# A change to a kernel

A Trainium2 kernel in raw Bass. Each change is traced through the code before it is run; then its result is given, and at the end why.

## The inputs

From the reference program:

~~~python
D_MODEL = 1024
BATCH = 1
SEQ = 256
DEPTH = 2
D_FF = 2816
RWKV_HEADS = 8
RWKV_HEAD_DIM = 64
RWKV_WIDTH = RWKV_HEADS * RWKV_HEAD_DIM
RWKV_DECAY_RANK = 32
RWKV_A_RANK = 32
RWKV_GATE_RANK = 96
MLSTM_HEADS = 4
MLSTM_HEAD_DIM = 128
MLSTM_WIDTH = MLSTM_HEADS * MLSTM_HEAD_DIM
MLSTM_CONV = 4
MLSTM_CHUNK = 128
RWKV_COLS = 3 * RWKV_WIDTH + RWKV_DECAY_RANK + RWKV_A_RANK + RWKV_GATE_RANK
MLSTM_COLS = 4 * MLSTM_WIDTH + 2 * MLSTM_HEADS
GATE_COLS = 2 * D_MODEL
N_IN = RWKV_COLS + MLSTM_COLS + GATE_COLS
RMS_EPS = 1e-6
RWKV_GN_EPS = 64e-5
MLSTM_NORM_EPS = 1e-5
L2_EPS = 1e-12
kernel_name = 'hybrid_rwkv7_mlstm_macaron_adaln'
~~~

The reference program's inputs, by name, type and shape:

~~~text
x: float32 [1, 256, 1024]
c: float32 [1, 1024]
ada_w: float32 [2, 1024, 9216]
ada_b: float32 [2, 9216]
norm_g: float32 [2, 3, 1024]
ffn_w_in: float32 [2, 2, 1024, 5632]
ffn_w_out: float32 [2, 2, 2816, 1024]
mix_w_in: float32 [2, 1024, 5800]
rwkv_mu: float32 [2, 1696]
rwkv_w0: float32 [2, 512]
rwkv_w_up: float32 [2, 32, 512]
rwkv_a0: float32 [2, 512]
rwkv_a_up: float32 [2, 32, 512]
rwkv_g_up: float32 [2, 96, 512]
rwkv_k_k: float32 [2, 512]
rwkv_k_a: float32 [2, 512]
rwkv_r_k: float32 [2, 8, 64]
rwkv_ln_g: float32 [2, 512]
rwkv_ln_b: float32 [2, 512]
mlstm_conv_w: float32 [2, 4, 1024]
mlstm_conv_b: float32 [2, 1024]
mlstm_gate_b: float32 [2, 8]
mlstm_ln_g: float32 [2, 512]
branch_w_rwkv: float32 [2, 512, 1024]
branch_w_mlstm: float32 [2, 512, 1024]
mix_w_out: float32 [2, 1024, 1024]
final_g: float32 [1024]
~~~

## The kernel

This version passes the check below. Parts that the changes do not touch are left out, as marked.

~~~python
from contextlib import ExitStack
import numpy as np
import concourse.bass as bass
from concourse import mybir
F32 = mybir.dt.float32
ALU = mybir.AluOpType
ACT = mybir.ActivationFunctionType
AXX = mybir.AxisListType.X
P = 128
D = 1024
KT = D // P
T = 256
TT = T // P
# ... lines 14 to 19 left out
SLOT = 3 * D
FULLS = 8
END_BANKS = (1, 2, 3, 7)
RW = 512
# ... lines 24 to 30 left out
C_IF = C_O + 512
C_GR = C_IF + 8
C_GM = C_GR + D
PROJ = [
# ... lines 35 to 37 left out
    [(384, 128, 0), (1024, 256, 128)],
    [(1280, 256, 0), (C_Q, 128, 256)],
    [(C_Q + 128, 384, 0)],
    [(C_K, 384, 0)],
    [(C_K + 384, 128, 0), (C_V, 256, 128)],
    [(C_V + 256, 256, 0), (C_O, 128, 256)],
    [(C_O + 128, 384, 0)],
]
WIDE = [max(at + w for _, w, at in block) for block in PROJ]
N_PROJ = len(PROJ)
U_GATES = NC + N_PROJ
U_BRANCH = U_GATES + KT
U_OUT = U_BRANCH + 4
# ... lines 51 to 57 stand in the diff
    last, places, held, had = [-1] * RING_CELLS, [], [], []
    def oldest(size, withheld):
        starts = [c for c in range(0, RING_CELLS, size) if not set(range(c, c + size)) & withheld]
        return min(starts, key=lambda c: max(last[c:c + size]))
    withheld = set()
    for u in range(DEPTH * USES):
        if u % USES == HELD_FROM:
            c = oldest(3, set())
            held.append(c)
            had.append(max(last[c:c + 3]))
            withheld = set(range(c, c + 3))
        if u % USES == HELD_TO:
            withheld = set()
# ... lines 71 to 76 left out
PAIRS = (("k 1", 2, 0, (2, 0), (2, 128)), ("q 1", 0, 1, (5, 128), (5, 256)), ("mk 0", 2, 0, (6, 0), (6, 128)),
         ("mk 1", 0, 1, (6, 256), (7, 0)),
# ... lines 79 to 82 left out
    i, at = PAIR_NAMES.index(label), 2 if buffers else 1
# ... lines 84 to 120 left out
    before, done = 0.0, []
# ... lines 122 to 136 left out
class Steps:
    def __init__(self, name, numbers, sem):
        self.name, self.sem = name, sem
        self.known = numbers.get(name)
        self.numbers = numbers
        self.count = 0
        self.layer = None
        self.labels = {}
    def step(self, label=None, layer=None):
        self.count += 1
        if label is not None:
            key = (self.layer if layer is None else layer, label)
            assert key not in self.labels, key
            self.labels[key] = self.count
        return self.sem, 1
    def close(self):
        self.numbers[self.name] = self.labels
    def at(self, l, label):
        if self.known is None:
            return self.sem, 1
        return self.sem, self.known[(l, label)]
    def last(self, l=None):
        return self.sem, self.count
def trunk(nc, numbers, x_in, c_in, ada_w, ada_b, norm_g, ffn_w_in, ffn_w_out, mix_w_in, rwkv_mu, rwkv_w0,
          rwkv_w_up, rwkv_a0, rwkv_a_up, rwkv_g_up, rwkv_k_k, rwkv_k_a, rwkv_r_k, rwkv_ln_g, rwkv_ln_b,
          conv_w, conv_b, gate_b, mlstm_ln_g, branch_r, branch_m, w_out, final_g, out):
    with ExitStack() as ctx:
        def sb(name, shape):
            return ctx.enter_context(nc.sbuf_tensor(name, shape, F32))
        def sem(name):
            return ctx.enter_context(nc.semaphore(name))
        def view(flat, *shape):
            names = "abcd"[:len(shape)]
            return flat.rearrange("p (" + " ".join(names) + ") -> p " + " ".join(names),
                                  **dict(zip(names, shape)))
        x = sb("x", [P, KT, T])
        xn = sb("xn", [P, TT, D])
        hT = sb("hT", [P, KT, T])
# ... lines 175 to 181 left out
        gate_c = sb("gate_c", [P, KT])
        shift_c = sb("shift_c", [P, KT])
        scale_c = sb("scale_c", [P, KT])
        cond = sb("cond", [P, KT])
        final_c = sb("final_c", [P, KT])
        ahead_c = sb("ahead_c", [P, 3])
        rs = sb("rs", [P, T])
        rstd = sb("rstd", [P, TT])
# ... lines 190 to 196 left out
        up_g = sb("up_g", [96, RW])
# ... lines 198 to 212 left out
        low_g = sb("low_g", [96, T])
# ... lines 214 to 239 left out
        def group_set(flat):
            return (view(flat[:, 0:1024], 2, TT, 2, P), view(flat[:, 1024:1536], 2, T),
# ... lines 242 to 244 left out
        v_tm = carve(4, TT, P)
        b_tm = carve(4, TT, P)
        region = taken[0]
        k_tm = carve(4, TT, P)
# ... lines 249 to 259 left out
        v_aug = carve(TT, NH, 129)
# ... lines 261 to 266 left out
        mrb = carve(16, 64)
        o64 = carve(16, 32)
        mk = carve(16, P)
# ... lines 270 to 274 left out
        uz = carve(16, P)
        h_s = carve(12, 64)
        qt = view(set_0[:, 1024:2048], 8, P)
# ... lines 278 to 280 left out
        y_squares = view(mrb.rearrange("p a b -> p (a b)"), 2, 8, 64)
# ... lines 282 to 284 left out
        final_diag = view(raw[:, :, :].rearrange("p a b -> p (a b)")[:, 0:D], KT, P)
        scaled = view(arena[:, 0:KT * (T + 1)], KT, T + 1)
        quarters = view(xn[:, :, :].rearrange("p a b -> p (a b)"), 2, 4, 2, P)
        in_sums = view(ada_stage[:, :, :, :].rearrange("p a b c -> p (a b c)"), 2, 4, 4, P)
        in_t_sums = [view(flat, 4, P) for flat in (ada_acc[:, 0, :], ada_acc[:, 1, :], ada_turn[:, :], arena[:, 15616:16128])]
        in_parts = view(xn[:, 1, 0:5 * P], 5, P)
        gate_parts = view(xn[:, 0, 0:4 * P], 4, P)
        shift_tmp = view(xn[:, 0, 0:512], 2, T)
        y_tmp = layer_sets[0][0][2]
        branch_gates = view(ada_stage[:, :, :, :].rearrange("p a b c -> p (a b c)"), KT, 2, T)
        merged = view(xn[:, :, :].rearrange("p a b -> p (a b)"), KT, T)
        yn_r = xn[:, :, 0:512]
        yn_m = xn[:, :, 512:1024]
        ps = ctx.enter_context(nc.psum_tensor("ps", [P, 8, 512], F32))
        def quad(b):
            return view(ps[:, b, :], 4, P)
        def duo(b):
# ... lines 302 to 307 stand in the diff
        ada_done = sem("ada_done")
        c_full = sem("c_full")
        x_full = sem("x_full")
        g_full = sem("g_full")
        params_full = sem("params_full")
        stored = sem("stored")
        gu_ready = sem("gu_ready")
        sil_ready = sem("sil_ready")
        hid_ready = sem("hid_ready")
        w_summed = sem("w_summed")
        t_summed = sem("t_summed")
        h_summed = sem("h_summed")
        x_products = sem("x_products")
        z_products = sem("z_products")
        x_copied = sem("x_copied")
        z_copied = sem("z_copied")
        parts_ready = sem("parts_ready")
        PE = Steps("pe_done", numbers, sem("pe_done"))
        DV = Steps("dve_done", numbers, sem("dve_done"))
        AC = Steps("act_done", numbers, sem("act_done"))
        PO = Steps("pool_done", numbers, sem("pool_done"))
        def slot(l, use, size=SLOT):
            at = 1024 * RING[l * USES + use][0]
            return ring[:, at:at + size]
        def full_of(l, use):
            return slot_full[(l * USES + use) % FULLS]
        def t_sums_done(l, name):
            return 4 * (1 + [(None, "start"), (0, "mixer"), (0, "half 1"), (1, "mixer")].index((l, name)))
        def landed(l, use):
            u = l * USES + use
            return full_of(l, use), 16 * sum(FILL[n % USES] for n in range(u % FULLS, u + 1, FULLS))
        def tile_weights(l, place):
            b, at = place
            return view(slot(l, NC + b, 8 * WIDE[b]), 8, WIDE[b])[:, :, at:at + P]
        def pair_weights(l, label):
            _, _, _, top, bottom = PAIRS[PAIR_NAMES.index(label)]
            if bottom is None:
                w = view(slot(l, U_GATES + top, 2048), 2, 8, P)
                return w[:, 0], w[:, 1]
            return tile_weights(l, top), tile_weights(l, bottom)
        def gate_blocks(l, ct):
            flat = slot(l, U_GATES + ct)
# ... lines 350 to 365 left out
        def up_weights(l, half, p):
            return view(slot(l, up_use(half, p), 4096), 8, 2, 2 * P)
        def down_weights(l, half, p):
            return view(slot(l, down_use(half, p), 2048), 2, 2, 4, P)
        def steps_before(l, half):
            return (2 * l + half) * STEPS
        def first_rows(col, n):
            return ada_w[0, n * 512:n * 512 + 512, col:col + BLOCK].rearrange("(k p) n -> p k n", p=P)
        def unit_rows(l, col, n):
            return ada_w[l, n * 256:n * 256 + 256, col:col + WIDE_BLOCK].rearrange("(k p) n -> p k n", p=P)
        def wide_stage(v):
            return view(ada_stage[:, v % 2].rearrange("p a b -> p (a b)"), 2, WIDE_BLOCK)
        def t_hid_done(l, half, p):
            batch = next(n for n, (_, end) in enumerate(T_BATCHES) if p < end)
            return 4 * ((2 * l + half) * len(T_BATCHES) + batch + 1)
# ... lines 381 to 386 stand in the diff
                if before >= 0:
                    sp.wait_ge(slot_free, before + 1)
                waited[0] = max(waited[0], before + 1)
                assert u < FULLS or waited[0] >= u - FULLS + 1, u
            def ffn(l, half):
                win = ffn_w_in[l:l + 1, half, :, :].rearrange("a (k p) (g n) -> p (a k) g n", p=P, g=2)
                for p in range(PAIRS_FF):
                    use, col = up_use(half, p), 2 * P * p
                    room(l, use)
                    rows = slice(KT // 2 if l == half == p == 0 else 0, KT)
                    for g in range(2):
                        sp.dma_start(up_weights(l, half, p)[:, rows, g, :], win[:, rows, g, col:col + 2 * P])\
                          .then_inc(full_of(l, use), 16)
                for p in range(PAIRS_FF):
                    use, row = down_use(half, p), 2 * P * p
                    room(l, use)
                    sp.dma_start(view(slot(l, use, 2048), 2, D),
                                 ffn_w_out[l:l + 1, half, row:row + 2 * P, :].rearrange("a (c p) n -> p (a c) n", p=P))\
                      .then_inc(full_of(l, use), 16)
            sp.dma_start(rows_c[:, :], c_in.rearrange("a (k p) -> (a k) p", p=P)).then_inc(c_full, 16)
            sp.dma_start(xn[:, :, :], x_in.rearrange("b (t p) d -> p (b t) d", p=P)).then_inc(x_full, 16)
            for u in (4, 5, 2, 3, 6, 7):
                sp.dma_start(ada_first[:, u - 2], first_rows(u // 2 * BLOCK, u % 2))\
                  .then_inc(first_full[u - 2], 16)
                if u == 5:
                    win = ffn_w_in[0:1, 0, :, :].rearrange("a (k p) (g n) -> p (a k) g n", p=P, g=2)
                    for g in range(2):
                        sp.dma_start(up_weights(0, 0, 0)[:, 0:KT // 2, g, :], win[:, 0:KT // 2, g, 0:2 * P])\
                          .then_inc(half_full, 16)
            for l in range(DEPTH):
                ll = bass.ds(l, 1)
                ffn(l, 0)
                win = mix_w_in[ll, :, :].rearrange("a (k p) n -> p (a k) n", p=P)
                for b, pieces in enumerate(PROJ):
                    use = NC + b
                    room(l, use)
                    dst = view(slot(l, use, 8 * WIDE[b]), 8, WIDE[b])
# ... lines 424 to 444 stand in the diff
                    sp.dma_start(view(slot(l, use, 2048), 8, 256),
                                 w_out[ll, :, n * 256:n * 256 + 256].rearrange("a (k p) n -> p (a k) n", p=P))\
                      .then_inc(full_of(l, use), 16)
                ffn(l, 1)
            for t in range(TT):
                for n in range(2):
                    sp.wait_ge(*(AC if n else DV).at("end", f"out {t} {n}"))
                    sp.dma_start(out[0, t * P:t * P + P, n * 512:n * 512 + 512], xn[:, t, n * 512:n * 512 + 512])\
                      .then_inc(stored, 16)
            sp.wait_ge(stored, TT * 2 * 16)
        @block.gpsimd
        def _(po):
# ... lines 457 to 469 left out
            for n, value in enumerate((RMS_EPS, GN_EPS, ML_EPS, float(np.log(2.0 ** 8)))):
# ... lines 471 to 496 left out
            def of_chunks(tile):
                for c in range(2):
                    po.wait_ge(*PO.last(None))
                    rows = slice(64 * c, 64 * c + 64)
                    po.tensor_copy(tile[rows, :], full[rows, rows]).then_inc(*PO.step())
            def of_blocks(tile):
                for r in range(4):
                    po.wait_ge(*PO.last(None))
                    rows = slice(32 * r, 32 * r + 32)
                    po.tensor_copy(tile[rows, :], full[rows, rows]).then_inc(*PO.step())
            full = y_r[:, 0, 0:P]
            for n, first in enumerate((0, 1, 0)):
# ... lines 509 to 512 left out
            for n, size in enumerate((16, 32)):
# ... lines 514 to 520 left out
            for l in range(DEPTH):
                for half in range(2):
# ... lines 523 to 526 left out
                    for n, (layer, col) in enumerate(ada_blocks(l, half)):
                        for h in range(UNITS):
# ... lines 529 to 534 left out
                            po.dma_start(wide_stage(v), unit_rows(layer, col, h)).then_inc(ada_full[v % 2], 16)
            PO.close()
        @block.scalar
        def _(ac):
            def act(out_, in_, func, label=None, **kw):
                nc.scalar.activation(out_, in_, func, **kw).then_inc(*AC.step(label))
            def scaled_ahead(l, name):
                for k in range(KT):
# ... lines 543 to 562 left out
            def ffn(l, half, before):
                nc.scalar.preload_act_table(ACT.Silu)
                for s in range(STEPS):
# ... lines 566 to 573 left out
                    if s == 0 and before[1] != "start":
# ... lines 575 to 577 left out
                        continue
                    if s == 1 and before[1] != "start":
# ... lines 580 to 582 left out
                        continue
                    if s < 2:
                        ac.wait_ge(gu_ready, n + 1)
                        nc.scalar.activation(sil[:, s, :], ps[:, 4 + s, 0:256], ACT.Silu).then_inc(sil_ready, 1)
                        continue
                    i, (bank_x, _, bank_z), part = pairs_before(l, half, p), up_banks(p), parts[p % 2]
                    ac.wait_ge(x_products, 3 * i + 1)
                    nc.scalar.activation(part[:, 0, :], ps[:, bank_x, 0:256], ACT.Copy).then_inc(x_copied, 1)
# ... lines 591 to 593 left out
                    nc.scalar.activation(part[:, 1, :], ps[:, bank_x, 0:256], ACT.Copy).then_inc(x_copied, 1)
                    ac.wait_ge(z_products, 2 * i + 1)
                    nc.scalar.activation(part[:, 2, :], ps[:, bank_z, 0:256], ACT.Copy).then_inc(z_copied, 1)
                    ac.wait_ge(x_products, 3 * i + 3)
                    nc.scalar.activation(part[:, 3, :], ps[:, bank_x, 0:256], ACT.Copy).then_inc(x_copied, 1)
# ... lines 599 to 604 left out
            def params_of(l, first=0, end=N_PARAM_DMAS):
                def rows(src):
                    return src.rearrange("a (r p) -> (a r) p", p=P)
                ll = slice(l, l + 1)
                params = (
                    (rows_a[R_ADA:R_ADA + 72, :], rows(ada_b[ll, :])),
                    (rows_a[R_NORM:R_NORM + 24, :], norm_g[ll, :, :].rearrange("a n (r p) -> (a n r) p", p=P)),
                    (rows_b[RB_MU:RB_MU + 12, :], rows(rwkv_mu[ll, 0:C_WA])),
                    (rows_b[RB_MUWA:RB_MUWA + 1, 0:64], rwkv_mu[ll, C_WA:C_G]),
                    (rows_b[RB_MUG:RB_MUG + 1, 0:96], rwkv_mu[ll, C_G:C_Q]),
                    (rows_b[RB_W0:RB_W0 + 4, :], rows(rwkv_w0[ll, :])),
                    (rows_b[RB_A0:RB_A0 + 4, :], rows(rwkv_a0[ll, :])),
                    (rows_b[RB_KK:RB_KK + 4, :], rows(rwkv_k_k[ll, :])),
                    (rows_b[RB_KA:RB_KA + 4, :], rows(rwkv_k_a[ll, :])),
                    (rows_b[RB_RK:RB_RK + 4, :], rwkv_r_k[ll, :, :].rearrange("a (r h) n -> (a r) (h n)", h=2)),
                    (rows_b[RB_LNG:RB_LNG + 4, :], rows(rwkv_ln_g[ll, :])),
                    (rows_b[RB_LNB:RB_LNB + 4, :], rows(rwkv_ln_b[ll, :])),
                    (rows_b[RB_CW:RB_CW + 32, :], conv_w[ll, :, :].rearrange("a w (r p) -> (a w r) p", p=P)),
                    (rows_b[RB_CB:RB_CB + 8, :], rows(conv_b[ll, :])),
                    (rows_b[RB_MLG:RB_MLG + 4, :], rows(mlstm_ln_g[ll, :])),
                    (rows_b[RB_BI:RB_BI + 1, 64:68], gate_b[ll, 0:4]),
                    (rows_b[RB_BI:RB_BI + 1, 96:100], gate_b[ll, 4:8]),
                    (up_wa[0:32, :], rwkv_w_up[ll, :, :].rearrange("a r n -> (a r) n")),
                    (up_wa[32:64, :], rwkv_a_up[ll, :, :].rearrange("a r n -> (a r) n")),
                    (up_g[:, :], rwkv_g_up[ll, :, :].rearrange("a r n -> (a r) n")),
# ... lines 630 to 633 left out
            for t in range(TT):
# ... lines 635 to 648 left out
            for l in range(DEPTH):
# ... lines 650 to 655 left out
                def raw_tiles(first, bank, label):
                    ac.wait_ge(*PE.at(l, label))
                    act(raw[:, first:first + 2, 1:T + 1], duo(bank), ACT.Copy, label)
                def conv_tiles(first, bank, label):
                    ac.wait_ge(*PE.at(l, label))
                    act(conv_in[:, first:first + 2, 3:T + 3], duo(bank), ACT.Copy, label)
# ... lines 662 to 673 left out
                def sigmoids(g):
                    ac.wait_ge(*PE.at(l, f"up w {g}"))
                    ac.wait_ge(*PE.at(l, f"up {g}"))
                    for n, (dst, rows) in enumerate(((sw, RB_W0), (aa, RB_A0))):
                        for q in range(2):
                            p = 2 * g + q
                            act(dst[:, q, :], duo(6 + n)[:, q, :], ACT.Sigmoid, f"sigmoids {g}" if n and q else None,
# ... lines 681 to 698 left out
                ac.wait_ge(*PE.at(l, "low rank"))
                act(raw_wa[:, 1:T + 1], ps[0:100, 1, 0:256], ACT.Identity, "low rank w",
                    bias=par_b[0:100, RB_BI:RB_BI + 1])
                act(raw_g[:, 1:T + 1], ps[0:96, 1, 256:512], ACT.Copy, "low rank")
                ac.wait_ge(*PE.at(l, "k 0"))
                act(raw[:, 5, 1:T + 1], duo(0)[:, 1, :], ACT.Copy, "k 0")
# ... lines 705 to 721 left out
                ac.wait_ge(*DV.at(l, "low rank shifted"))
                act(low_wa[0:32, :], low_wa[0:32, :], ACT.Tanh, "tanh")
                act(low_g[:, :], low_g[:, :], ACT.Sigmoid, "low g")
# ... lines 725 to 734 left out
                first_of("mk 0")
                first_of("mk 1")
# ... lines 737 to 741 left out
                act(sig_o[:, 0:2, :], duo(0), ACT.Sigmoid, "o 0")
# ... lines 743 to 746 left out
                for b in range(2):
                    ac.wait_ge(*PE.at(l, f"state {b}"))
                    act(c_aug[:, 2 * b:2 * b + 2, :], duo(4 + b)[:, :, 0:129], ACT.Copy, f"state {b}")
                ac.wait_ge(*PE.at(l, "o 1"))
                act(sig_o[:, 2:4, :], duo(1), ACT.Sigmoid, "o 1")
# ... lines 752 to 758 left out
                def turned(name):
                    ac.wait_ge(*PE.at(l, f"turned {name}"))
                    dst = {"v": v_tm, "b": b_tm, "k": k_tm}[name].rearrange("p q t c -> p (q t) c")
# ... lines 762 to 801 left out
                for n, bank in ((0, 3), (1, 2)):
                    ac.wait_ge(*PE.at(l, f"uz {n}"))
                    act(uz[:, 8 * n:8 * n + 8:2, :], quad(bank), ACT.Copy, f"uz {n}")
# ... lines 805 to 834 left out
            act(rstd[:, :], ps[:, 0, 0:TT], ACT.Sqrt, "root", scale=1.0 / D, bias=eps[:, 0:1])
            ac.wait_ge(*DV.at("end", "rstd"))
            for t in range(TT):
# ... lines 838 to 841 left out
        def _(dv):
# ... lines 843 to 882 left out
            def modulated(l, name):
# ... lines 884 to 886 left out
                for b in range(1, 4):
                    two, k = slice(2 * b, 2 * b + 2), 2 * b + 1
# ... lines 889 to 894 left out
            def squares(l, name):
                for b in range(2):
                    two = slice(2 * b, 2 * b + 2)
# ... lines 898 to 914 left out
            def ffn_up(l, half, before):
                for s in range(STEPS):
# ... lines 917 to 947 left out
                    V.tensor_tensor(part[:, 1, :], part[:, 1, :], ps[:, bank_z, 0:256], ALU.add).then_inc(parts_ready, 1)
# ... lines 949 to 958 left out
                    V.tensor_tensor(dst[:, :, P:T], part[:, 1, :].rearrange("p (c n) -> p c n", c=2),
                                    part[:, 2, :].rearrange("p (c n) -> p c n", c=2), ALU.mult).then_inc(hid_ready, 1)
# ... lines 961 to 1164 left out
            for l in range(DEPTH):
# ... lines 1166 to 1345 left out
                dv.wait_ge(*AC.at(l, "low rank"))
# ... lines 1347 to 1438 left out
                def power(label):
                    dv.wait_ge(*PE.at(l, label))
                    for g in (1, 0):
                        part = px[:, 1, 8 * g:8 * g + 8]
# ... lines 1443 to 1498 left out
                dv.wait_ge(*PE.at(l, "mrb"))
# ... lines 1500 to 1503 left out
                for n, bank in ((0, 1), (1, 0)):
                    dv.wait_ge(*PE.at(l, f"uz {n}"))
# ... lines 1506 to 1513 left out
                dv.wait_ge(*PE.at(l, "qt"))
# ... lines 1515 to 1557 left out
                for j in range(4):
                    part = branch_gates[:, 2 * j:2 * j + 2, 1, :]
# ... lines 1560 to 1563 left out
                for j in range(4):
                    two = slice(2 * j, 2 * j + 2)
                    part = branch_gates[:, two, 0, :]
# ... lines 1567 to 1618 left out
        def _(pe):
            def mm(out_, lhsT, rhs, start=True, stop=True, **kw):
                return nc.tensor.matmul(out_, lhsT, rhs, start=start, stop=stop, **kw)
# ... lines 1622 to 1660 left out
            def ffn(l, half, name, before):
# ... lines 1662 to 1728 left out
                def down_product(number, p):
# ... lines 1730 to 1741 left out
                    for i in range(4):
                        last = mm(quad(bank)[:, i, :], a[:, i, :], b, start=(p == i == 0),
                                  stop=(p == PAIRS_FF - 1), skip_group_check=True)
# ... lines 1745 to 1779 left out
            for t in range(TT):
                for k in range(KT):
# ... lines 1782 to 1793 left out
            def row_columns(n, at):
                pe.wait_ge(*AC.at(None, f"row {n}"))
                for i in range(4):
                    last = mm(ps[:, 3, at + i:at + i + 1], xn[0:1, n, i * P:i * P + P], ident[0:1, 0:1],
                              start=(i == 0), skip_group_check=True)
                return last
            def first_halves(s, halves=(0, 1)):
                w = up_weights(0, 0, 0)
                for g in halves:
                    for k in range(KT // 2):
                        if s == g == 0:
                            hT_ready(None, "start", k)
                        mm(duo(4 + s)[:, g, :], w[:, k, g, s * P:s * P + P], hT[:, k, :], start=(g == k == 0),
                           stop=False, skip_group_check=True)
            pe.wait_ge(*AC.at(None, "cond"))
            pe.wait_ge(*AC.at(None, "x 1 1"))
            ada_row(0, 0, KT).then_inc(*PE.step("row 0"))
# ... lines 1811 to 1825 left out
            for l in range(DEPTH):
# ... lines 1827 to 1830 left out
                def block_of(b):
                    use = NC + b
                    pe.wait_ge(*landed(l, use))
                    return view(slot(l, use, 8 * WIDE[b]), 8, WIDE[b])
                def product(out_, w, cols, tokens=None, after=False):
                    for k in range(KT):
                        if after:
                            hT_ready(l, "half 0", k)
                        if tokens is None:
                            last = mm(out_, w[:, k, cols], hT[:, k, :], start=(k == 0), stop=(k == KT - 1))
                        else:
                            last = mm(out_, hT[:, k, tokens], w[:, k, cols], start=(k == 0), stop=(k == KT - 1))
# ... lines 1843 to 1846 left out
                def tile(bank, n, w, at, rows=P, label=None, after=False):
                    last = product(ps[0:rows, bank, n * 256:n * 256 + 256], w, slice(at, at + rows), after=after)
# ... lines 1849 to 1882 left out
                def gates(place):
                    x11, x12, x21, x22 = (lambda j, k=k, t=t: hT[:, k + j, t:t + P] for k in (0, 4) for t in (0, P))
                    t1, t2, t3, t4 = (lambda j, t=t: t[:, j, :] for t in in_t_sums)
                    both = view(ps[:, 6:8, :].rearrange("p a b -> p (a b)"), 8, P)
                    for ct, n in gate_sevenths(place):
                        a11, s4, s3, a22, s1, s2 = gate_blocks(l, ct)
                        a12 = s4
                        if n == 0:
                            pe.wait_ge(*landed(l, U_GATES + ct))
                            pe.wait_ge(*DV.at(l, f"gates {ct - 1} bank read" if ct > 2 else "num read"))
                        elif n == 3:
                            pe.wait_ge(*DV.at(l, f"s3 gates {ct}"))
                        elif n == 4:
                            pe.wait_ge(*DV.at(l, f"s2 gates {ct}"))
                            if ct > 2:
                                pe.wait_ge(*DV.at(l, f"gates {ct - 1}"))
                        elif n == 6:
                            pe.wait_ge(*DV.at(l, f"s4 gates {ct}"))
                        at, w, x_ = ((0, a11, x11), (1, a12, x21), (3, a22, t4), (2, s3, t3), (4, s2, t2), (5, s1, t1),
                                     (6, s4, x22))[n]
                        for j in range(4):
                            last = mm(both[:, at, :], w[:, j, :], x_(j), start=(j == 0), stop=(j == 3))
                            if j == 0 and owed[0]:
                                last.then_inc(slot_free, 1)
                                owed[0] = False
                        if n == 1:
                            last.then_inc(*PE.step(f"gates {ct} a12"))
                        elif n == 3:
                            last.then_inc(*PE.step(f"gates {ct} bank"))
                        elif n == 6:
                            last.then_inc(*PE.step(f"gates {ct}"))
                            owed[0] = True
                def r_up(g):
                    for q in range(2):
                        p = 2 * g + q
                        for n, rows in enumerate((slice(0, 32), slice(32, 64))):
                            last = mm(duo(6 + n)[:, q, :], up_wa[rows, p * P:p * P + P], low_wa[rows, :])
# ... lines 1920 to 1940 left out
                tile(1, 1, w, 128, rows=96, label="low rank")
                tile(0, 1, w, 224, label="k 0")
                owed[0] = True
                pe.wait_ge(*AC.at(l, "low rank w"))
                pe.wait_ge(*DV.at(l, "proj 0"))
                for bank, rows in ((5, slice(64, 68)), (4, slice(96, 100))):
# ... lines 1947 to 1954 left out
                pe.wait_ge(*DV.at(l, "low rank shifted"))
# ... lines 1956 to 1959 left out
                pe.wait_ge(*AC.at(l, "low rank"))
# ... lines 1961 to 1984 left out
                pair("mk 0")
# ... lines 1986 to 1988 left out
                pair("mk 1")
                owed[0] = True
                w = block_of(7)
                pe.wait_ge(*DV.at(l, "mk 0"))
                def values(half, at, *tiles):
                    for t in tiles:
                        last = product(ps[:, 2 + t, half * 256:half * 256 + 256], w, slice(at, at + 256),
                                       slice(t * P, t * P + P))
# ... lines 1997 to 2004 left out
                for h in range(NH):
                    rows = slice(32 * h, 32 * h + 32)
# ... lines 2007 to 2010 left out
                for n, (row, c) in enumerate(((c_, 0), (c_, 1), (en, 0), (en, 1), (wi, 0))):
# ... lines 2012 to 2014 left out
                pe.wait_ge(*DV.at(l, "mk 1"))
# ... lines 2016 to 2035 left out
                for h in range(NH):
                    if h % 2 == 0:
                        pe.wait_ge(*DV.at(l, f"weights {h // 2}"))
                    last = mm(duo(4 + h // 2)[:, h % 2, 0:129], wk[:, h, :], v_aug[:, 0, h, :])
# ... lines 2040 to 2059 left out
                chunks = [slice(64 * c, 64 * c + 64) for c in range(2)]
                def turned_heads():
                    pe.wait_ge(*DV.at(l, "m normed"))
                    for h in range(NH):
                        for c in range(2):
                            last = turn(duo(4 + h // 2)[:, h % 2, c * P:c * P + P], yn_m[:, c, h * P:h * P + P])
                        if h % 2:
                            last.then_inc(*PE.step(f"y_m {h // 2}"))
                heads = [(q, t, h, slice(64 * h, 64 * h + 64)) for q in range(4) for t in range(TT) for h in range(2)]
                quarter = [slice(32 * r, 32 * r + 32) for r in range(4)]
                def home(c, h):
                    return chunks[(c + h) % 2]
                def turned(name):
                    source = {"v": lambda q, t: raw[:, 8 + q, 1 + t * P:1 + t * P + P],
                              "b": lambda q, t: sets[q // 2][3][:, 0, q % 2, t * P:t * P + P],
                              "k": lambda q, t: sets[q // 2][3][:, 1, q % 2, t * P:t * P + P]}[name]
                    for q in range(4):
                        for t in range(TT):
                            at = 64 * (2 * q + t)
                            for h, hh in enumerate(chunks):
                                last = nc.tensor.transpose(ps[:, h, at:at + 64], source(q, t)[hh], ident[hh, hh])
# ... lines 2081 to 2095 left out
                for q, t, h, hh in heads:
                    ar, bt, kt, hats = sets[q // 2]
                    at = 64 * (2 * q + t)
                    for r, rows in enumerate(quarter):
                        begin = t * P + 64 * (r // 2)
                        last = mm(ps[rows, h, at + 32 * (1 - r % 2):at + 64], ar[hh, q % 2, t, 0, rows],
                                  bt[hh, q % 2, begin:begin + 32 + 32 * (r % 2)])
                last.then_inc(*PE.step("n"))
                gates("n")
                def products_mk(g):
                    ar, bt, kt, hats = sets[g]
                    for q, t, h, hh in heads[0:8]:
                        at = P * (2 * q + t)
                        for c in range(2):
                            last = mm(ps[home(c, h), 4 + h, at:at + P], kt[hh, q, t * P + 64 * c:t * P + 64 * c + 64],
                                      ar[hh, q, t, :, chunks[c]])
# ... lines 2112 to 2146 left out
                for q in range(4):
                    for t in range(TT):
# ... lines 2149 to 2159 left out
                for q, t, h, hh in heads:
                    i, at = 4 * q + 2 * t + h, 64 * (2 * q + t)
                    for c in range(2):
                        last = mm(ps[chunks[c], 4 + h, at:at + 64], mk[home(c, h), i, 0:64], v_tm[home(c, h), q, t, hh])
# ... lines 2164 to 2168 left out
                for q, t, h, hh in heads:
                    ar, bt, kt, hats = sets[q // 2]
                    at = 64 * (2 * q + t)
                    for c in range(2):
                        last = mm(ps[home(c, h), 4 + h, at:at + 64], bt[hh, q % 2, t * P + 64 * c:t * P + 64 * c + 64],
                                  ar[hh, q % 2, t, 1, chunks[c]])
                last.then_inc(*PE.step("mrb"))
# ... lines 2176 to 2179 left out
                for n, banks in enumerate(((3, 1), (2, 0))):
                    for e in range(4 * n, 4 * n + 4):
                        at = e % 4 * P
                        for h in range(2):
                            for c in range(2):
                                last = mm(ps[home(c, h), banks[h], at:at + P], xf[chunks[c], 2 * e + h, :],
                                          az[chunks[c], 2 * e + h, :])
                    last.then_inc(*PE.step(f"uz {n}"))
                gates("i")
                pe.wait_ge(*AC.at(l, "uz 1"))
                pe.wait_ge(*DV.at(l, "uz 1"))
                def chunks_of(t, first, end):
                    return range(max(2 * t, first), min(2 * t + 2, end))
                for q, t, h, hh in heads:
                    for c in chunks_of(t, 1, 3):
                        last = mm(ps[hh, 1 + c, 64 * q:64 * q + 64], uz[home(c, h), 4 * q + 2 * t + h, 0:64],
                                  b_tm[home(c, h), q, t, hh])
                last.then_inc(*PE.step("gt"))
                for q in range(4):
                    for t in range(TT):
                        for n in range(2):
                            for h, hh in enumerate(chunks):
                                for c in chunks_of(t, 0, 3):
                                    at, rows = 64 * (q + 4 * (c // 2)), home(c, h)
                                    dst = ps[hh, c % 2, at:at + 64]
                                    if n == 0:
                                        mm(dst, b_tm[rows, q, t, hh], uz[rows, 4 * q + 2 * t + h, 64:128], stop=False)
# ... lines 2207 to 2217 stand in the diff
                    return ps[:, 4 + h, (4 * t + q) * 64:(4 * t + q) * 64 + 64]
                def chain_step(c):
                    for q in range(4):
                        for h in range(2):
                            hh = slice(64 * h, 64 * h + 64)
                            at = 256 * (c - 1) + 64 * q
                            last = mm(ps[hh, 2, at:at + 64], gt_s[hh, 2 * q + c - 1, :], state(q, c)[hh, :])
                    last.then_inc(*PE.step(f"chain {c}"))
                gates("j")
# ... lines 2227 to 2248 stand in the diff
                        cc = chunks[c % 2]
# ... lines 2250 to 2260 stand in the diff
                            last = turn(duo(2 + b)[:, p % 2, t * P:t * P + P], yn_r[:, t, p * P:p * P + P])
                    last.then_inc(*PE.step(f"y turned {b}"))
                def branch(n, j, y, label):
                    use = U_BRANCH + 2 * n + j // 2
                    if j % 2 == 0:
                        pe.wait_ge(*landed(l, use))
                    w = view(slot(l, use, 2048), 4, 512)
                    for i in range(2):
                        at = (2 * j + i) % 4 * P
                        for k in range(4):
                            last = mm(duo(4 + j)[:, i, :], w[:, k, at:at + P], y[:, k, :], start=(k == 0),
                                      stop=(k == 3))
# ... lines 2273 to 2290 left out
                def out_pair(p):
                    w = view(slot(l, U_OUT + p, 2048), 8, 2, P)
# ... lines 2293 to 2333 left out
                w = view(slot(l, U_OUT + 3, 2048), 8, 256)
                pe.wait_ge(*landed(l, U_OUT + 3))
                for i in range(2):
                    for k in range(KT):
                        last = mm(duo(6)[:, i, :], w[:, k, i * P:i * P + P], merged[:, k, :], start=(k == 0),
                                  stop=(k == KT - 1))
# ... lines 2340 to 2348 left out
            for b in range(4):
                pe.wait_ge(*DV.at(DEPTH - 1, f"x half 1 {b}"))
                if b == 3:
                    pe.wait_ge(*DV.at(DEPTH - 1, "end squares"))
                    for n in range(2):
                        for t in range(TT):
                            last = mm(ps[:, 0, t:t + 1], hT[:, n, t * P:t * P + P], ones[:, 0:1],
                                      start=(n == t == 0), stop=(n == 1), skip_group_check=True)
                    last.then_inc(*PE.step("sum"))
                for k in (2 * b, 2 * b + 1):
                    for t in range(TT):
# ... lines 2360 to 2380 left out
~~~

## The check

Each version is built for the chip and then run in the instruction-level simulator with its race detector on. The run must end, and the outputs must be finite and agree with the reference within bounds. A version can fail by a data race, a semaphore race, a deadlock, NaN or inf, wrong values, a read of memory that it has not written, or a refusal by the build. The simulator fills memory that was never written with NaN and refuses most reads of bytes that still belong to an earlier tile.

## Change 1, to the kernel above

~~~diff
--- before.py
+++ after.py
@@ -51,7 +51,8 @@
 N_MIX = N_PROJ + KT + 4 + 4
 USES = NC + N_MIX + NC
 FFN_FILL, FFN_CELLS = [2] * PAIRS_FF + [1] * PAIRS_FF, [4] * PAIRS_FF + [2] * PAIRS_FF
-FILL = FFN_FILL + [len(b) for b in PROJ] + [2] * KT + [1] * 4 + [1] * 4 + FFN_FILL
+PIECES, LANES, PACED_BRANCH = 8, 3, 2
+FILL = FFN_FILL + [len(b) for b in PROJ] + [1] * KT + [1] * 4 + [1] * 4 + FFN_FILL
 CELLS = FFN_CELLS + [3] * (N_PROJ + KT + 4) + [2] * 4 + FFN_CELLS
 HELD_FROM, HELD_TO = NC + 4, U_BRANCH + 2
 def ring_places():
@@ -302,6 +303,7 @@
             return view(ps[:, b, :], 2, T)
         slot_full = [sem(f"slot_full{s}") for s in range(FULLS)]
         slot_free = sem("slot_free")
+        lane_full = [sem(f"lane_full{n}") for n in range(LANES)]
         ada_full = [sem(f"ada_full{s}") for s in range(2)]
         first_full = [sem(f"first_full{s}") for s in range(6)]
         half_full = sem("half_full")
@@ -381,6 +383,7 @@
         block = ctx.enter_context(nc.Block())
         @block.sync
         def _(sp):
+            in_lane = [0] * LANES
             waited = [0]
             def room(l, use):
                 u, before = l * USES + use, RING[l * USES + use][1]
@@ -424,21 +427,37 @@
                     for col, width, at in pieces:
                         sp.dma_start(dst[:, :, at:at + width], win[:, :, col:col + width])\
                           .then_inc(full_of(l, use), 16)
+                def piece(n, use, dst, source):
+                    if n == PIECES - 1:
+                        for lane, count in zip(lane_full, in_lane):
+                            sp.wait_ge(lane, 16 * count)
+                        sp.dma_start(dst, source).then_inc(full_of(l, use), 16)
+                        return
+                    lane = n % LANES
+                    if n >= LANES:
+                        sp.wait_ge(lane_full[lane], 16 * in_lane[lane])
+                    sp.dma_start(dst, source).then_inc(lane_full[lane], 16)
+                    in_lane[lane] += 1
                 for ct in range(KT):
                     use = U_GATES + ct
                     room(l, use)
-                    for n, col in enumerate((C_GR, C_GM)):
-                        sp.dma_start(view(slot(l, use, 2048), 2, 8, P)[:, n],
-                                     win[:, :, col + ct * P:col + ct * P + P]).then_inc(full_of(l, use), 16)
+                    for n in range(PIECES):
+                        col, k = (C_GR, C_GM)[n % 2] + ct * P, slice(n // 2 * 2, n // 2 * 2 + 2)
+                        piece(n, use, view(slot(l, use, 2048), 2, 8, P)[:, n % 2, k], win[:, k, col:col + P])
                 for n in range(4):
                     use = U_BRANCH + n
                     cols = slice(n % 2 * 512, n % 2 * 512 + 512)
                     room(l, use)
                     if use == HELD_TO:
                         sp.wait_ge(*DV.at(l, "qt"))
-                    sp.dma_start(view(slot(l, use, 2048), 4, 512),
-                                 (branch_m, branch_r)[n // 2][ll, :, cols].rearrange("a (k p) n -> p (a k) n", p=P))\
-                      .then_inc(full_of(l, use), 16)
+                    dst = view(slot(l, use, 2048), 4, 512)
+                    source = (branch_m, branch_r)[n // 2][ll, :, cols].rearrange("a (k p) n -> p (a k) n", p=P)
+                    if n >= PACED_BRANCH:
+                        sp.dma_start(dst, source).then_inc(full_of(l, use), 16)
+                        continue
+                    for i in range(PIECES):
+                        k, part = i // 2, slice(i % 2 * 256, i % 2 * 256 + 256)
+                        piece(i, use, dst[:, k:k + 1, part], source[:, k:k + 1, part])
                 for n in range(4):
                     use = U_OUT + n
                     room(l, use)
@@ -2207,11 +2226,6 @@
                                     else:
                                         last = mm(dst, k_tm[rows, q, t, hh], v_tm[rows, q, t, hh], start=False)
                 last.then_inc(*PE.step("h"))
-                for q, t, h, hh in heads:
-                    i, at = 4 * q + 2 * t + h, (2 * q + t) * 64
-                    for c in range(2):
-                        last = mm(ps[hh, 4 + c, at:at + 64], uz[home(c, h), i, 0:64], mrb[home(c, h), i, :])
-                last.then_inc(*PE.step("qt"))
                 def state(q, c):
                     return h_s[:, 3 * q, :] if c == 1 else s_s[:, 2 * q + c - 2, :]
                 def y_of(q, t, h):
@@ -2227,22 +2241,34 @@
                 pe.wait_ge(*AC.at(l, "h"))
                 pe.wait_ge(*DV.at(l, "gt"))
                 chain_step(1)
-                pe.wait_ge(*DV.at(l, "qt"))
-                for q in range(4):
-                    for t in range(TT):
-                        for n in range(2):
-                            for h, hh in enumerate(chunks):
-                                for c in range(2):
-                                    i, rows, dst = 4 * q + 2 * t + h, home(c, h), y_of(q, t, h)[chunks[c], :]
-                                    if n == 0:
-                                        mm(dst, mrb[rows, i, :], uz[rows, i, 64:128], start=q == t == 0,
-                                           skip_group_check=True)
-                                    else:
-                                        mm(dst, mk[rows, i, 64:128], v_tm[rows, q, t, hh], start=False,
-                                           skip_group_check=True)
+                for q, t, h, hh in heads:
+                    i, at = 4 * q + 2 * t + h, (2 * q + t) * 64
+                    for c in range(2):
+                        last = mm(ps[hh, 4 + c, at:at + 64], uz[home(c, h), i, 0:64], mrb[home(c, h), i, :])
+                last.then_inc(*PE.step("qt"))
+                def y_inside():
+                    for q in range(4):
+                        for t in range(TT):
+                            for n in range(2):
+                                for h, hh in enumerate(chunks):
+                                    for c in range(2):
+                                        i, rows, dst = 4 * q + 2 * t + h, home(c, h), y_of(q, t, h)[chunks[c], :]
+                                        if n == 0:
+                                            mm(dst, mrb[rows, i, :], uz[rows, i, 64:128], start=q == t == 0,
+                                               skip_group_check=True)
+                                        else:
+                                            mm(dst, mk[rows, i, 64:128], v_tm[rows, q, t, hh], start=False,
+                                               skip_group_check=True)
+                gates("k")
                 pe.wait_ge(*DV.at(l, "chain 1"))
                 chain_step(2)
-                gates("k")
+                pe.wait_ge(*DV.at(l, "qt"))
+                y_inside()
+                pe.wait_ge(*AC.at(l, "low g"))
+                for b in range(2):
+                    for p in (2 * b, 2 * b + 1):
+                        last = mm(duo(b)[:, p % 2, :], up_g[:, p * P:p * P + P], low_g[:, :])
+                    last.then_inc(*PE.step(f"g {b}"))
                 pe.wait_ge(*DV.at(l, "chain 2"))
                 for q, t, h, hh in heads:
                     for c in chunks_of(t, 1, 4):
@@ -2250,11 +2276,6 @@
                         last = mm(y_of(q, t, h)[cc, :], qt[hh, 2 * q + t, cc], state(q, c)[hh, :],
                                   start=False, stop=True, skip_group_check=True)
                 last.then_inc(*PE.step("y"))
-                pe.wait_ge(*AC.at(l, "low g"))
-                for b in range(2):
-                    for p in (2 * b, 2 * b + 1):
-                        last = mm(duo(b)[:, p % 2, :], up_g[:, p * P:p * P + P], low_g[:, :])
-                    last.then_inc(*PE.step(f"g {b}"))
                 def y_turned(b):
                     for p in (2 * b, 2 * b + 1):
                         for t in range(TT):
~~~

### Trace

1. The hunks in order.
- H1: adds `PIECES, LANES, PACED_BRANCH = 8, 3, 2`; `FILL` for the gate uses goes from 2 to 1.
- H2: three new semaphores `lane_full0..2`.
- H3: `in_lane`, a count of DMAs per lane.
- H4: `piece()`. Gate slots and branch slots n = 0, 1 load as 8 DMAs; pieces 0..6 increment `lane_full`, piece 7 increments `full_of(l, use)`.
- H5: the "qt" matmuls (banks 4, 5) leave their place after "h".
- H6: "qt" now follows `chain_step(1)`. `gates("k")` (bank 7) comes next, then `chain_step(2)` (bank 2), `y_inside()` (banks 4, 5), the "g" matmuls (banks 0, 1), the wait on "chain 2" and "y".
- H7: the "g" block and its wait on "low g" leave their place after "y".

2. H1: does `FILL` match the increments? A gate use now gets one `then_inc(full_of(l, use), 16)`, from piece 7, and `FILL` says 1. Branch uses 0 and 1 get one from piece 7, branch uses 2 and 3 one from the whole DMA; `FILL` stays 1. `landed()` sums `FILL`, so its values follow, and the counts agree.

3. H4, lanes run by hand. First gate, `in_lane = [0,0,0]`:
- n = 0, 1, 2: no wait, lanes 0, 1, 2; counts [1,1,1].
- n = 3 waits lane 0 ≥ 16, n = 4 lane 1 ≥ 16, n = 5 lane 2 ≥ 16; counts [2,2,2].
- n = 6 waits lane 0 ≥ 32; counts [3,2,2].
- n = 7 waits 48, 32, 32, then issues onto `slot_full`.

Second gate: n = 0..2 issue without a wait, but piece 7 of the first gate already waited for all lanes. Counts become [4,3,3], and n = 3 waits 64. After 20 paced uses the counts are [60,40,40] and the last waits are 960, 640, 640.
Can two DMAs be in flight on one lane? The Trainium skill, "DMA: Bandwidth & Descriptors", warns that two DMAs in flight on one semaphore can fill each other's count. Each lane DMA is issued only after the lane has reached its full total, so each lane holds one at a time. Piece 7 is issued after pieces 0..6 have landed, so its increment covers the whole slot.

4. H4, coverage and shapes. Gate: n = 0 takes `C_GR`, k 0:2; n = 1 takes `C_GM`, k 0:2; n = 7 takes `C_GM`, k 6:8. Both sides are [128, 2, 128], and both halves get all 8 k. Branch: i = 0 gives k 0, columns 0:256; i = 7 gives k 3, columns 256:512; both sides are [128, 1, 256]. Destinations are disjoint, `room(l, use)` precedes piece 0, and all are fp32 copies on SP with no cast. The lane waits depend only on DMAs already issued, so they form no cycle.

5. H5, H6: "qt" in banks 4, 5. It writes `ps[hh, 4 + c, at:at + 64]`, with `at` from 0 (q = 0, t = 0) to 448 (q = 3, t = 1). It only moves later, past `gates("j")`, `AC "h"` and `DV "gt"`, so every wait that freed those banks still precedes it. Its inputs `uz` and `mrb` are read again by `y_inside()` later, as before. VectorE waits at `dv.wait_ge(*PE.at(l, "qt"))`, and `y_inside()` overwrites the banks only after `pe.wait_ge(*DV.at(l, "qt"))`, which the diff keeps.

6. Does the later "qt" close a cycle? TensorE now needs `AC "h"`, `DV "gt"` and the VectorE labels of `gates("j")` before it signals "qt". If VectorE waits on PE "qt" before producing any of them, both engines stop. VectorE's order is in lines 1506 to 1557, which are left out but for line 1514, the wait on PE "qt". The old TensorE order waited on `DV "gt"`, then "qt", then "chain 1". The new one waits on "chain 1" before "qt", which is harmless in either VectorE order, because PE signals "chain 1" and "qt" with no wait between them. `gates("k")` now precedes the wait on "chain 1". It hangs only if VectorE produces the k labels behind a wait on PE "chain 2". The question stays open on unseen lines.

7. SP's `sp.wait_ge(*DV.at(l, "qt"))` stands at `use == HELD_TO`, branch n = 2. All gate slots and branches 0, 1 are issued before it, so `gates("k")` does not depend on it. The `room()` waits and the `owed` increments of `slot_free` keep their number and their order among the gates.

8. Written-bits in banks 4, 5. The Trainium skill, "PSUM — Partial Sum Buffer", states that a first matmul clears the bits of its bank on the quadrants it writes. In `y_inside()`, `start=q == t == 0` fires at n = 0 for h = 0, 1 and c = 0, 1, which covers both banks and both partition halves. Between it and "y" there now stand only the "g" matmuls, with `start=True` in banks 0 and 1. The accumulation of "y" onto banks 4, 5 is undisturbed.

9. `chain_step(2)` writes bank 2, columns 256:512, after `DV "chain 1"`, as before. `gates("k")` in bank 7 carries its own waits inside `gates()`. Neither gains an unguarded neighbour.

10. H6, H7: "g" moves earlier, writing `duo(0)` and `duo(1)`. Who last read these banks? The "h" matmuls write `ps[hh, c % 2, ...]`, banks 0 and 1; "gt" writes `ps[hh, 1 + c, ...]` for c = 1, 2, banks 2 and 3. "uz" used banks 3, 1, 2, 0, released by `AC "uz 1"` and `DV "uz 1"`. The reader of "h" is released by `pe.wait_ge(*AC.at(l, "h"))`, before `chain_step(1)`. The move passes over one wait only, `DV "chain 2"`, and over the "y" matmuls. The old position had also passed `DV "chain 1"` and `DV "qt"`, and the new one still does. A VectorE read of bank 0 or 1 between those labels and "chain 2" would race. `chain_step` reads its state from SBUF (`h_s`, `s_s`) and writes bank 2, and no printed line reads bank 0 or 1 there. The readers themselves are in left-out lines.

11. Inputs of "g": `low_g` is written by the activation labelled "low g", and `pe.wait_ge(*AC.at(l, "low g"))` moves with the block. That label comes early in ScalarE's stream, before its "uz" copies, so it is already met. `up_g` is a parameter load covered earlier. The reader of "g" waits by label and can only start sooner. Whether it relied on PE "y" coming before "g" is not printed.

12. Weighing. The lane scheme, the counts and the coverage close on printed lines. No fault is certain. Two are possible on unseen lines: a deadlock from VectorE's order against the later "qt" and earlier `gates("k")`, and, less likely, a race around the earlier "g". The riskiest new access is the write of "g" into banks 0 and 1, closed by `pe.wait_ge(*AC.at(l, "h"))`. The forecast is a pass, with deadlock as the next most likely outcome.

Verdict before the run: it passes the check (chance of passing: 66 in 100).

### Result

The version failed with a data race.

~~~text
PsumBankConflict: PSUM bank conflict (core 0): PE WRITE(ps) and the earlier PE WRITE(ps) both use PSUM bank 4, partitions 64-95, and nothing orders them: the earlier instruction is PE instruction #2412 and engine PE is only synchronized with PE instructions through #2350. PSUM collision: two Tensor Engine matmuls from different row tiles (stationary operands at SBUF partitions 64 and 0, tiling mode 64x64) write the same PSUM bank quadrant (partitions 64-127 and 64-127) without ordering. The PE array runs different row tiles of one tiling mode concurrently; on trn2 this is NRT error 1004 (PSUM_COLLISION) at 4 or more fp32 columns per matmul and silently wrong sums at 1-2 columns.
Prior Instruction I-8448 :  PE Matmult out=[dt.float32@ps_set+264640:[[4096, 64], [1, 64]]] in=[dt.float32@arena_set+1036160:[[16128, 64], [1, 64]], dt.float32@arena_set+1043776:[[16128, 64], [1, 64]]] start_tensor_calc=False stop_tensor_calc=True tile_size=(64, 64) tile_position=(64, 64) 
Current Instruction I-8457 :  PE Matmult wait:S[dve_done]>=429 out=[dt.float32@ps_set+264192:[[4096, 64], [1, 64]]] in=[dt.float32@arena_set+14848:[[16128, 64], [1, 64]], dt.float32@arena_set+1088:[[16128, 64], [1, 64]]] start_tensor_calc=False stop_tensor_calc=True tile_size=(64, 64) tile_position=(0, 64) 
~~~

## Trying a fix

Two matmuls write bank 4, partitions 64-127. The prior one, column 448, stationary at partition 64, is the `mk` product of `y_inside()` at q = 3, t = 1, h = 0, c = 1. The current one, column 0, stationary at partition 0, is the first "y" product. PE is synchronized only through #2350, not #2412. Formerly `chain_step(2)` followed these products, so the wait on `DV` "chain 2" implied their completion. Moving `y_inside()` behind `chain_step(2)` broke that. Bank 5 has the same slip at h = 1, c = 1: rows 0:64, then 64:128. A completion wait must stand before "y". Increment "g 0" follows `y_inside()` on PE, so waiting for it covers both banks, needs no new step and keeps the new order.

~~~diff
--- before.py
+++ after.py
@@ -2271,4 +2271,5 @@
                     last.then_inc(*PE.step(f"g {b}"))
                 pe.wait_ge(*DV.at(l, "chain 2"))
+                pe.wait_ge(*PE.at(l, "g 0"))
                 for q, t, h, hh in heads:
                     for c in chunks_of(t, 1, 4):
~~~

Matmuls complete in program order, so "g 0" reaching its count means every `y_inside()` write has landed before "y" starts. The wait names an increment issued earlier on PE, so it closes no cycle; the uncounted "g 1" increment is ordered after the counted one. No count changes. What remains is a fault hidden behind this one, likely in left-out readers of "g" or "y" that relied on their old order. A pass is the likelier outcome. Chance of passing: 83 in 100.

The patched version passed the check.

With the wait on "g 0" the run reports no conflict in bank 4 or 5, of which the failing run had named only bank 4; the patched version was not run on a chip. The patch is a cure, and the change's new order stays. "y" now starts only after `y_inside()` and the two "g" matmuls in bank 0 have completed. That "chain 2" formerly "implied their completion" rests on left-out VectorE lines. The message agrees with it: if only matmuls are numbered, #2412 is the 62nd of the 64 in `y_inside()`, and #2350 is the last of `chain_step(2)`.

## Why change 1 failed

The Trainium skill, "PSUM — Partial Sum Buffer", leaves it to software to synchronise different row tiles that write one bank, in disjoint columns too. Before the change `chain_step(2)` stood between `y_inside()` and "y", so the wait on "chain 2" likely protected both; VectorE's side is left out. On a chip an overlap gives error 1004; whether the six matmuls in between already prevent one was not run.

The trace in hindsight. Step 8 reached the place and tested the wrong rule. It noted "Between it and "y" there now stand only the "g" matmuls" and closed with "The accumulation of "y" onto banks 4, 5 is undisturbed". It checked the written-bits alone, although the page it cited warns about row tiles. The printed code showed the mismatch: `y_inside()` takes its operands from `home(c, h)` and "y" from `hh`, and these differ for odd c. Step 9 said that neither block gains an unguarded neighbour, but did not ask what the old position of `chain_step(2)` had ordered. Step 12 therefore named the wrong riskiest access. The counts of steps 2 to 5 hold on recount. The patched version keeps the later "qt", the earlier `gates("k")` and the earlier "g", so neither suspected fault appeared in the simulator.

To carry over. When TensorE blocks are reordered, compare the operand start partitions of the matmuls that write the same PSUM bank and quadrant. Where they use different row tiles of one tiling mode, check that an explicit drain stands between them, or that a wait before the later one still depends, directly or through another engine, on a semaphore increment attached to the earlier matmul or to a matmul that TensorE issues after it.
